# A change to a kernel

A Trainium2 kernel in raw Bass. Each change is traced through the code before it is run; then its result is given, and at the end why.

## The inputs

From the reference program:

~~~python
D_MODEL = 4096
BATCH = 1
SEQ = 256
DEPTH = 1
MLA_HEADS = 16
Q_LORA_RANK = 1024
KV_LORA_RANK = 512
QK_NOPE_DIM = 128
QK_ROPE_DIM = 64
QK_HEAD_DIM = QK_NOPE_DIM + QK_ROPE_DIM
V_HEAD_DIM = 128
MLA_WIDTH = MLA_HEADS * V_HEAD_DIM
ROPE_THETA = 10000.0
Q_BLOCK = 128
DIL_GROUPS = ((128, 1), (512, 4), (2048, 16))
N_DIL_GROUPS = 3
DSWA_HEADS_PER_GROUP = 8
DSWA_HEADS = N_DIL_GROUPS * DSWA_HEADS_PER_GROUP
DSWA_HEAD_DIM = 128
DSWA_QKV_WIDTH = DSWA_HEADS * DSWA_HEAD_DIM
DSWA_WIDTH = DSWA_HEADS_PER_GROUP * DSWA_HEAD_DIM
REL_BUCKETS = 32
REL_MAX_DISTANCE = 1024
DEEPNORM_ALPHA = (2.0 * DEPTH) ** 0.25
DEEPNORM_BETA = (8.0 * DEPTH) ** -0.25
LN_EPS = 1e-5
RMS_EPS = 1e-6
NEG_INF = -1e30
IN_SPLITS = (
    Q_LORA_RANK,
    KV_LORA_RANK + QK_ROPE_DIM,
    DSWA_QKV_WIDTH,
    DSWA_QKV_WIDTH,
    DSWA_QKV_WIDTH,
    MLA_WIDTH,
    DSWA_WIDTH,
    D_MODEL,
    D_MODEL,
)
IN_WIDTH = sum(IN_SPLITS)
DSWA_V_START = IN_OFFSETS[3]
~~~

The reference program's inputs, by name, type and shape:

~~~text
x: float32 [1, 256, 4096]
emb_ln_g: float32 [4096]
emb_ln_b: float32 [4096]
rel_bias: float32 [32, 24]
w_in: float32 [1, 4096, 22080]
q_a_norm_g: float32 [1, 1024]
w_q_b: float32 [1, 1024, 3072]
kv_a_norm_g: float32 [1, 512]
w_kv_b: float32 [1, 512, 4096]
w_o_mla: float32 [1, 2048, 4096]
w_o_dswa: float32 [1, 1024, 4096]
w_out: float32 [1, 4096, 4096]
ln_g: float32 [1, 4096]
ln_b: float32 [1, 4096]
~~~

## The kernel

This version passes the check below. Parts that the changes do not touch are left out, as marked.

~~~python
import numpy as np
from contextlib import ExitStack, contextmanager
import concourse.bass as bass
from concourse import mybir
F32 = mybir.dt.float32
F32R = mybir.dt.float32r
ALU = mybir.AluOpType
ACT = mybir.ActivationFunctionType
AX = mybir.AxisListType
P = 128
D = 4096
SEQ = 256
TT = SEQ // P
Q_RANK, KV_RANK = 1024, 512
MLA_HEADS, NOPE, ROPE, HD = 16, 128, 64, 128
QHD = NOPE + ROPE
MLA_W = MLA_HEADS * HD
GROUPS = ((128, 1), (512, 4), (2048, 16))
NG, GH = len(GROUPS), 8
DS_W = GH * HD
QKV_W = NG * DS_W
# ... lines 22 to 26 left out
COL_KVA = COL_QA + Q_RANK
COL_DQ = COL_KVA + KV_RANK + ROPE
COL_DK = COL_DQ + QKV_W
COL_DV = COL_DK + QKV_W
COL_GM = COL_DV + QKV_W
COL_GD = COL_GM + MLA_W
COL_RM = COL_GD + DS_W
COL_RD = COL_RM + D
# ... lines 35 to 38 left out
CW = 512
RING = 4
XPARTS = D // CW
AHEAD = 3
Z_CUTS = (0, 2, 4, 8, 16, 24, 32)
WARM = 3
# ... lines 45 to 65 stand in the diff
    return g + sevens_before(g)
def pair_loads(p):
    return [(0, 2, BLOCK_COLS[2 * p])] if BLOCK_COLS[2 * p + 1] == BLOCK_COLS[2 * p] + CW else \
        [(i, 1, BLOCK_COLS[2 * p + i]) for i in range(2)]
# ... lines 70 to 84 left out
    both = np.stack([np.concatenate([cos, cos], -1), np.concatenate([-sin, sin], -1)], 0)
# ... lines 86 to 100 left out
class Chunk:
    def __init__(self, w, col, per, left, slots, kt, width, side):
        self.w, self.col, self.per, self.left = w, col, per, left
        self.slots, self.kt, self.width, self.side = slots, kt, width, side
class Section:
    def __init__(self, name, turns, chunks):
        self.name, self.turns, self.chunks = name, turns, chunks
        self.per_slot, self.per_chunk = sum(c.slots for c in chunks), len(chunks)
def sections():
    def full(col, per, side, w="in"):
        return Chunk(w, col, per, "h", KT // 2, 2, CW, side)
    def unit(u, per, side):
# ... lines 113 to 125 stand in the diff
                + [Chunk("in", COL_KVA + half * n, 0, "h", KT // 2, 2, half, s) for n, s in ((0, "qa0"), (1, "kva0"))]
                + [full(COL_QA + CW, 0, "kva1")]),
        Section("gates", None,
                [full(COL_GM, 0, "qa1")]),
        Section("unit0", None, unit(0, 0, "gm0")),
        Section("mla", 6, unit(1, 1, "mla")),
# ... lines 132 to 146 stand in the diff
    ]
    slot = chunk = 0
    for s in out:
        s.slot0, s.chunk0 = slot, chunk
# ... lines 151 to 155 left out
SECTIONS, NSLOTS, NCHUNKS = sections()
SEC = {s.name: s for s in SECTIONS}
def at(i, per, base):
    return base if i is None else i * per + base
# ... lines 160 to 168 left out
    for ci, c in enumerate(section.chunks):
# ... lines 170 to 172 left out
class Steps:
    def __init__(self, engine, sem):
        self.engine, self.sem, self.n, self.i, self.per = engine, sem, 0, None, 0
    def enter(self, i, per):
        self.i, self.per, self.base = i, per, self.n
    def leave(self, turns_):
        if self.i is not None:
            assert self.n - self.base == self.per, (self.sem, self.n - self.base)
            self.n = self.base + self.per * turns_
            self.i = None
    def done(self, ins):
        ins.then_inc(self.sem, 1)
# ... lines 185 to 191 stand in the diff
LAST_STORES = tuple((t, first, n) for t in range(TT) for first, n in ((0, 1), (1, 2), (3, 2), (5, 2), (7, 1)))
ROWS_LO = 32
ROWS = ROWS_LO + 3
# ... lines 195 to 200 left out
def program(nc, x, emb_g, emb_b, rel_bias, w_in, qa_g, w_qb, kva_g, w_kvb, w_om, w_od, w_out, ln_g, ln_b, out):
    ident_c = nc.inline_tensor(np.eye(P, dtype=np.float32), name="identity_const").ap()
    rope_c = nc.inline_tensor(rope_table(), name="rope_const").ap()
# ... lines 204 to 209 stand in the diff
        base = (nc.sbuf_base + 31) // 32 * 32
        OPER = base
        RINGS = OPER + 64 * K
        R_A = RINGS + 48 * K
        R_B = R_A + 32 * K
        R_C = R_B + 16 * K
        SMALL = R_C + 32 * K
        def sb(name, at_, shape, dt=F32):
            return nc.alloc_sbuf_tensor_at(name, shape, dt, offset=at_).ap()
# ... lines 219 to 255 left out
        a_sb = sb("a_sb", R_C, [P, TT, CW])
# ... lines 257 to 260 left out
        gate_sb = sb("gate_sb", R_C + 28 * K, [P, TT, CW])
# ... lines 262 to 265 left out
        ident = sb("ident", o, [P, P])
# ... lines 267 to 277 left out
        TAIL = o + 3328
# ... lines 279 to 290 left out
        probs = sb("probs", TAIL + 4 * K, [P, 2, TT, SEQ])
        k_sb = sb("k_sb", TAIL + 4 * K, [P, TT, 2, HD])
        probsT = sb("probsT", TAIL + 8 * K, [P, 2, TT, SEQ])
        qrope = sb("qrope", R_C + 31 * K, [P, TT, 2, ROPE])
        bias_sb = sb("bias_sb", TAIL, [P, 2, TT * SEQ])
# ... lines 296 to 304 stand in the diff
        emb_rows = [sb(f"emb_rows{n}", TAIL + (4 + 4 * n) * K, [P, 2, CW]) for n in range(2)]
        assert TAIL + 12 * K <= nc.sbuf_usable_end, (TAIL + 12 * K, nc.sbuf_usable_end)
        acc = [ctx.enter_context(nc.psum_tensor(f"acc{n}", [P, TT, CW], F32)) for n in range(2)]
        BK = [ctx.enter_context(nc.psum_tensor(f"bank{n}", [P, CW], F32)) for n in range(4)]
        bA, bB, bC, bD = BK
        def sem(name):
            return ctx.enter_context(nc.semaphore(name))
        w_loaded = [sem(f"w_loaded{n}") for n in range(RING)]
        w_hi_ready, w_lo_ready, slot_done, acc_free = (sem(n) for n in ("w_hi_ready", "w_lo_ready", "slot_done", "acc_free"))
        x_loaded = [sem(f"x_loaded{n}") for n in range(XPARTS)]
        consts_loaded, bias_in = sem("consts_loaded"), sem("bias_in")
        vector_step, pool_step, sqrt_ready, var_ready = (sem(n) for n in ("vector_step", "pool_step", "sqrt_ready", "var_ready"))
        gains_ps, gains_ready = sem("gains_ps"), sem("gains_ready")
        z_ready, hT_ps, hT_hi, hT_val, hT_lo = (sem(n) for n in ("z_ready", "hT_ps", "hT_hi", "hT_val", "hT_lo"))
        rows_ps, rows_ready, rows_ready2, rows_stored = (sem(n) for n in ("rows_ps", "rows_ready", "rows_ready2", "rows_stored"))
        sumsq_ready, normed, nT_ps, nT_hi, nT_val, nT_lo = (sem(n) for n in ("sumsq_ready", "normed", "nT_ps", "nT_hi", "nT_val", "nT_lo"))
        kpe_roped, kpe_ps, kpe_hi_ready, kpe_lo_ready = (sem(n) for n in ("kpe_roped", "kpe_ps", "kpe_hi_ready", "kpe_lo_ready"))
        gate_sig, gm_loaded, gm_gated = sem("gate_sig"), sem("gm_loaded"), sem("gm_gated")
        (q_evac, q_roped, qnT_ps, qpT_ps, knT_ps, qn_hi_ready, qp_hi_ready, kn_hi_ready, qk_lo_ready, scores, negmax, probs_ready,
         probsT_ps, probsT0, probsT1, o_ps, gated_ready, gT_ps, am_hi_ready, am_lo_ready) = (
            sem(n) for n in ("q_evac", "q_roped", "qnT_ps", "qpT_ps", "knT_ps", "qn_hi_ready", "qp_hi_ready", "kn_hi_ready",
                             "qk_lo_ready", "scores", "negmax", "probs_ready", "probsT_ps", "probsT0", "probsT1", "o_ps",
                             "gated_ready", "gT_ps", "am_hi_ready", "am_lo_ready"))
        (dT_ps, dTA_ready, dTB_ready, dscores, dnegmax, dprobs_ready, dprobsT_ps, dprobsT_ready, do_ps, do_ready,
         mdiff_ready, mexp_ready, mix_ready, bT_ps, b_hi_ready, b_lo_ready) = (
# ... lines 330 to 336 stand in the diff
            sem(n) for n in ("r_sig", "merged", "mT_ps", "m_hi", "m_lo", "h_done",
                             "ln_zeroed", "ln_raw_loaded", "ln_hi", "ln_lo", "last_ps", "last_taken", "shift_ready", "shift_ps",
# ... lines 339 to 348 stand in the diff
        weights = {"in": w_in[0], "qb": w_qb[0], "kvb": w_kvb[0], "om": w_om[0], "od": w_od[0], "out": w_out[0]}
        left = {"h": (oper_hi, oper_lo), "qa": (qa_hi, qa_lo), "kva": (kva_hi, kva_lo), "am": (am_hi, am_lo),
                "b": (b_hi, b_lo)}
        block = ctx.enter_context(nc.Block())
# ... lines 353 to 368 left out
        def chunk_index(section, i, ci):
            return at(i, section.per_chunk, section.chunk0 + ci)
        def wait_slot_done(engine, section, i, n):
            engine.wait_ge(slot_done, at(i, section.per_slot, section.slot0 + n + 1))
        def wait_before_rewrite(engine, semaphore, section, i, n):
# ... lines 374 to 382 stand in the diff
                return [c for c, ci, j, m in slots_of(s) if m == n][0]
            if si + 1 == len(SECTIONS) or s.name == "start":
                return None
            c = SECTIONS[si + 1].chunks[0]
            assert s.turns is None or (c.kt, c.width) == (s.chunks[0].kt, s.chunks[0].width)
            return c
        @block.sync
        def _(sp):
# ... lines 391 to 394 left out
            def quad_loads():
                for g in range(NQ):
# ... lines 397 to 399 left out
                    elif g in (2, 3):
                        sp.wait_ge(slot_done, SEC["start"].per_slot - (2 if g == 2 else 0))
                    elif g >= RAWS and (g - RAWS) % QUADS == 0:
                        sp.wait_ge(quad_done, g - RAWS + 1)
                    elif g >= RAWS:
                        sp.wait_ge(raw_free, g - RAWS - (g - RAWS) // QUADS)
# ... lines 406 to 409 left out
                sp.wait_ge(quad_done, NQ - 2)
# ... lines 411 to 429 left out
        def _(pe):
# ... lines 431 to 576 left out
            def mla_side(step, unit1, head1, chunks):
# ... lines 578 to 619 left out
                elif step == 7:
                    pe.wait_ge(gated_ready, unit1)
                    for hh in range(2):
                        for t in range(TT):
# ... lines 624 to 630 stand in the diff
                        for t in range(TT):
                            h = 2 * (n % 2) + hh
                            ins = pe.transpose(bank[:, hh * SEQ + t * P:hh * SEQ + (t + 1) * P],
                                               src[:, t, h * HD:(h + 1) * HD], ident)
                    ins.then_inc(dT_ps, 1)
            def att(g, i, j, free):
                kw = SEQ if g == 0 else P
                head = lambda h: at(i, NG * QUAD, g * QUAD + h)
                if j == 1:
                    heads_T(g, i, free)
                for h in range(QUAD):
                    if j == 3 * h + 3:
                        bank = BK[h % 2]
                        if h == 0:
                            pe.wait_ge(dTA_ready, at(i, 2 * NG, 2 * g + 2))
                            pe.wait_ge(dTB_ready, at(i, 2 * NG, 2 * g + 2))
                        for t in range(TT):
                            keys = dkT[:, h, :] if g == 0 else dkT[:, h, tok(t)]
                            ins = pe.matmul(bank[:, t * kw:(t + 1) * kw], dqT[:, h, tok(t)], keys, start=True, stop=True)
                        ins.then_inc(dscores, 1)
                    if j == 3 * h + 5:
                        pe.wait_ge(dprobs_ready, head(h) + 1)
                        for t in range(TT):
                            for kt in range(kw // P):
                                ins = pe.transpose(bC[:, kt * SEQ + t * P:kt * SEQ + (t + 1) * P],
                                                   dprobs[:, t * kw + kt * P:t * kw + (kt + 1) * P], ident)
                        ins.then_inc(dprobsT_ps, 1)
                    if j == 3 * h + 6:
                        pe.wait_ge(dprobsT_ready, head(h) + 1)
                        if h == 0:
                            pe.wait_ge(dv_loaded, at(i, 16 * NG, 16 * (g + 1)))
                        for t in range(TT):
                            for kt in range(kw // P):
                                v = dv_sb[:, kt if g == 0 else t, h * HD:(h + 1) * HD]
                                ins = pe.matmul(bD[:, (h % 2) * SEQ + t * P:(h % 2) * SEQ + (t + 1) * P],
                                                dprobsT[:, kt * SEQ + t * P:kt * SEQ + (t + 1) * P], v,
                                                start=kt == 0, stop=kt == kw // P - 1)
                        ins.then_inc(do_ps, 1)
            def side(s, i, c, ci, j):
# ... lines 670 to 690 left out
                    pe.wait_ge(kpe_lo_ready, 1)
                elif c.side in ("mla", "mla_kv", "mla_last"):
                    step = j + 4 if c.side == "mla_kv" else j
# ... lines 694 to 700 stand in the diff
                    for hh in range(2):
                        for t in range(TT):
# ... lines 703 to 716 stand in the diff
            pe.wait_ge(x_loaded[XPARTS - 2], 16)
            for n in range(WARM):
                pe.matmul(bC[:, :], ident[:, :], ident.rearrange("p (a n) -> p a n", a=1).broadcast_to([P, CW // P, P]), start=True, stop=True)
            for s in SECTIONS:
                if s.name == "gates":
                    column_pairs()
                with turns(nc, pe, s) as i:
                    for c, ci, j, n in slots_of(s):
# ... lines 725 to 733 left out
                        if c.left == "b" and j == 0:
                            pe.wait_ge(b_lo_ready, GH // 2)
# ... lines 736 to 743 left out
            def shift_to_rows(t):
                pe.wait_ge(shift_ready, t + 1)
                pe.transpose(bD[0:ROWS, tok(t)], shift_cols[:, t, 0:ROWS], ident).then_inc(shift_ps, 1)
# ... lines 747 to 765 left out
        def _(act):
            act.dma_start(vecs[0:KT, :], emb_g.rearrange("(k p) -> k p", p=P)).then_inc(consts_loaded, 16)
            act.dma_start(vecs[KT:2 * KT, :], emb_b.rearrange("(k p) -> k p", p=P)).then_inc(consts_loaded, 16)
            act.dma_start(vecs[2 * KT:2 * KT + 8, :], qa_g[0].rearrange("(k p) -> k p", p=P)).then_inc(consts_loaded, 16)
            act.dma_start(vecs[2 * KT + 8:NV, :], kva_g[0].rearrange("(k p) -> k p", p=P)).then_inc(consts_loaded, 16)
            act.dma_start(ident, ident_c).then_inc(consts_loaded, 16)
            def split_hi(s, i, c, n):
                act.wait_ge(w_loaded[n % RING], at(i, s.per_slot // RING * 16, ((s.slot0 + n) // RING + 1) * 16))
# ... lines 774 to 779 left out
            def hT_pair(b):
                act.wait_ge(hT_ps, b + 1)
                for a in range(2):
# ... lines 783 to 785 left out
                    act.activation(h_val[:, k % 4, :], BK[b % 4][:, a * SEQ:(a + 1) * SEQ], ACT.Identity,
                                   scale=gains[:, k:k + 1], bias=gains[:, KT + k:KT + k + 1]).then_inc(hT_val, 1)
# ... lines 788 to 793 left out
            def t_high(n):
                act.wait_ge(t_made, n + 1)
# ... lines 796 to 808 stand in the diff
                    act.wait_ge(q_loaded[r], quad_arrivals(g))
                act.activation(q_hi[h][:, 0:4, :], q_raw[r][:, :, :], ACT.Copy).then_inc(q_hi_ready, 1)
                if is_seven(g):
                    act.activation(q_hi[h][:, 4:7, :], q_sum[sevens_before(g) % 2][:, :, :], ACT.Copy).then_inc(q_hi_ready, 1)
            def first_product_out(p):
                act.wait_ge(quad_done, p * QUADS + QUADS - 1)
                if p:
                    act.wait_ge(fourth_stored, 16 * p)
                    act.wait_ge(blocks_stored, 32 * p)
                act.activation(c_sb[0], mixed_banks(p)[0], ACT.Copy).then_inc(p1_out, 1)
            def gate_pair(p):
                for n in gated_pieces(p):
                    c = {1: c_sb[3], 2: c_sb[2], 4: c_first[:, :, :]}[n]
                    act.wait_ge(c_done, 4 * p + n)
                    act.activation(c, c, ACT.Sigmoid).then_inc(c_gated, 1)
            def column_pairs():
# ... lines 825 to 832 left out
                act.wait_ge(quad_done, NQ - 1)
# ... lines 834 to 869 left out
            def att(g, i, j):
                kw = SEQ if g == 0 else P
                if j == 2:
                    for n, (dst, bank) in enumerate(((dkT, bA), (dqT, bC))):
                        act.wait_ge(dT_ps, at(i, 4 * NG, 4 * g + 2 * n + 1))
                        act.activation(dst[:, 0:2, :], bank[:, :].rearrange("p (a b) -> p a b", a=2), ACT.Copy).then_inc(dTA_ready, 1)
                for h in range(QUAD):
                    n1 = at(i, NG * QUAD, g * QUAD + h + 1)
                    if j == 3 * h + 3:
                        act.wait_ge(dnegmax, n1)
                        for t in range(TT):
                            ins = act.activation(dprobs[:, t * kw:(t + 1) * kw], s_sb[:, t * kw:(t + 1) * kw], ACT.Exp,
                                                 bias=stat[:, 8 + t:9 + t],
                                                 accum_out=den_sb[:, g, t * QUAD + h:t * QUAD + h + 1])
                        ins.then_inc(dprobs_ready, 1)
                    if j == 3 * h + 5:
                        act.wait_ge(dprobsT_ps, n1)
                        w = kw // P * SEQ
                        act.activation(dprobsT[:, 0:w], bC[:, 0:w], ACT.Copy).then_inc(dprobsT_ready, 1)
            def side(s, i, c, ci, j, n):
# ... lines 890 to 898 left out
                elif c.side == "kva1":
                    if j == 1:
                        act.wait_ge(acc_free, 3)
# ... lines 902 to 909 left out
                elif c.side == "qa1":
                    if j == 1:
                        act.wait_ge(acc_free, 4)
# ... lines 913 to 917 left out
                    if j in (10, 12, 14):
                        k = (j - 10) // 2
                        act.wait_ge(gm_loaded, 48)
                        act.activation(gm_sig[:, k, :, :], gm_sb[:, :, (k + 1) * CW:(k + 2) * CW], ACT.Sigmoid).then_inc(gate_sig, 1)
                elif c.side == "gm0" and j == 0:
                    wait_slot_done(act, s, i, n - 1)
                    act.activation(gm_sb[:, :, 0:CW], acc[(s.chunk0 + ci - 1) % 2][:, :, :], ACT.Sigmoid).then_inc(gate_sig, 1)
                elif c.side in ("mla", "mla_kv", "mla_last"):
                    step = j + 4 if c.side == "mla_kv" else j
                    unit = i if i is not None else MLA_HEADS // 2 - (1 if c.side == "mla_last" else 2)
# ... lines 928 to 938 stand in the diff
                    if j in (8, 9):
# ... lines 940 to 950 stand in the diff
                    cols = slice((j - 6) // 2 * D // 4, ((j - 6) // 2 + 1) * D // 4)
                    act.wait_ge(ln_raw_loaded, 64)
# ... lines 953 to 966 left out
            act.dma_start(relb[BUCKETS:BUCKETS + NG, :], group_c).then_inc(bias_in, 16)
            act.dma_start(bucket_sb[:, :], bucket_c).then_inc(bias_in, 16)
            for si, s in enumerate(SECTIONS):
                if s.name == "gates":
                    column_pairs()
                with turns(nc, act, s) as i:
                    for c, ci, j, n in slots_of(s):
                        side(s, i, c, ci, j, n)
                        if s.name == "gates" and n + AHEAD == RING - 1:
                            act.wait_ge(fourth_stored, 16 * PAIRS)
# ... lines 977 to 986 left out
        def _(dve):
# ... lines 988 to 1019 left out
            def evacuate(s, i, n, pieces):
                wait_slot_done(dve, s, i, n - 1)
                for dst, src in pieces:
                    ins = dve.tensor_copy(dst, src)
                ins.then_inc(acc_free, 1)
# ... lines 1025 to 1122 left out
            def silu(dst, src, sigmoids):
                dve.wait_ge(gate_sig, sigmoids)
                dve.tensor_tensor(dst, dst, src, ALU.mult).then_inc(acc_free, 1)
# ... lines 1126 to 1174 left out
            def att(g, s, i, j):
                kw = SEQ if g == 0 else P
                if j == 2:
                    for n, (dst, bank) in enumerate(((dkT, bB), (dqT, bD))):
                        dve.wait_ge(dT_ps, at(i, 4 * NG, 4 * g + 2 * n + 2))
                        dve.tensor_copy(dst[:, 2:4, :], bank[:, :].rearrange("p (a b) -> p a b", a=2)).then_inc(dTB_ready, 1)
                for h in range(QUAD):
                    head = g * QUAD + h
                    n1 = at(i, NG * QUAD, head + 1)
                    if j == 3 * h + 6:
                        dve.wait_ge(do_ps, n1)
                        dve.tensor_copy(o_sb[:, g, :, h, :], bD[:, (h % 2) * SEQ:(h % 2 + 1) * SEQ].rearrange(
                            "p (t d) -> p t d", t=TT)).then_inc(do_ready, 1)
                for h in range(QUAD):
                    head = g * QUAD + h
                    n1 = at(i, NG * QUAD, head + 1)
                    if j == 3 * h + 3:
                        dve.wait_ge(dscores, n1)
                        dve.wait_ge(bias_loaded[head % 2], at(i, bias_arrivals(NG * QUAD - 2 + head % 2), bias_arrivals(head)))
                        y = s_sb[:, 0:TT * kw].rearrange("p (t k) -> p t k", t=TT)
                        if g == 0:
                            b = bias_sb[:, h % 2, :].rearrange("p (t k) -> p t k", t=TT)[:, :, ::-1]
                        else:
                            b = bias_sb[:, h % 2, P - 1::-1].rearrange("p (a k) -> p a k", a=1).broadcast_to([P, TT, P])
                        steps.done(dve.scalar_tensor_tensor(
                            out=y, in0=BK[h % 2][:, 0:TT * kw].rearrange("p (t k) -> p t k", t=TT),
                            scalar=DS_SCALE, in1=b, op0=ALU.mult, op1=ALU.add))
                        steps.wait()
                        m = m_sb[:, g, :].rearrange("p (t h) -> p t h", t=TT)[:, :, h]
                        steps.done(dve.tensor_reduce(m, y, AX.X, ALU.max))
                        steps.wait()
                        dve.tensor_scalar(stat[:, 8:10], m, -1.0, None, ALU.mult).then_inc(dnegmax, 1)
            def side(s, i, c, ci, j, n):
                prev = acc[(s.chunk0 + ci - 1) % 2]
# ... lines 1209 to 1234 left out
                elif c.side == "qa0":
                    if j == 0:
                        evacuate(s, i, n, [(qa_sb[:, :, 0:CW], prev[:, :, :])])
                    if j == 2:
                        half = (ROWLEN + 1) // 2
                        dve.wait_ge(rows_ps, 1)
                        dve.tensor_copy(rowsb[:, half:ROWLEN], bB[0:NG * GH, 0:ROWLEN - half]).then_inc(rows_ready2, 1)
                elif c.side == "qa1":
# ... lines 1243 to 1248 left out
                    if j in (11, 13, 15):
                        k = (j - 11) // 2
                        dst = gm_sb[:, :, (k + 1) * CW:(k + 2) * CW]
                        dve.wait_ge(gate_sig, k + 1)
                        dve.tensor_tensor(dst, dst, gm_sig[:, k, :, :], ALU.mult).then_inc(gm_gated, 1)
# ... lines 1254 to 1259 left out
                elif c.side in ("mla", "mla_kv", "mla_last"):
# ... lines 1261 to 1264 left out
                    cols = lambda first, w: bass.ds(i * 2 * w + first, w) if i is not None \
                        else slice(unit * 2 * w + first, unit * 2 * w + first + w)
                    heads = bass.ds(i * 2, 2) if i is not None else slice(2 * unit, 2 * unit + 2)
                    mla_side(step, unit + 1, unit * 2 + 1, lambda t, hh: gm_sb[:, t, cols(hh * HD, HD)],
                             am_hi[:, heads, :], am_lo[:, heads, :])
# ... lines 1270 to 1298 stand in the diff
                        rows_again(None, 0, (j - 8) // 2)
                elif c.side[:3] == "fin" and j in (8, 10):
                    rows_again(i, int(c.side[3]) + 1, (j - 8) // 2)
# ... lines 1302 to 1316 left out
            def rows_again(i, block0, t):
                cols = bass.ds(i * (2 * CW) + block0 * CW, CW) if i is not None else slice(block0 * CW, (block0 + 1) * CW)
                g, b = emb_rows[block0 % 2][:, 0, :], emb_rows[block0 % 2][:, 1, :]
                if t == 0:
                    dve.wait_ge(x_again[block0 % 2], at(i, 16, 16 * (block0 // 2 + 1)))
                    dve.wait_ge(emb_loaded[block0 % 2], at(i, 32, 32 * (block0 // 2 + 1)))
# ... lines 1323 to 1330 left out
            def residual(s, i, n, block0, prev):
                dve.wait_ge(slot_done, at(i, s.per_slot, s.slot0 + n))
                blocks = SEC["out"].per_chunk
                dve.wait_ge(h_done, at(i, blocks, block0 + 1))
                cols = bass.ds(i * (blocks * CW) + block0 * CW, CW) if i is not None else slice(block0 * CW, (block0 + 1) * CW)
                y = resid[:, :, cols]
                dve.scalar_tensor_tensor(out=y, in0=y, scalar=ALPHA, in1=prev[:, :, :], op0=ALU.mult,
                                         op1=ALU.add).then_inc(acc_free, 1)
                dve.wait_ge(acc_free, at(i, blocks, SEC["out0"].chunk0 + block0 + 1))
# ... lines 1340 to 1343 left out
            def scale_by_gain(block0, cols, loaded):
                dve.wait_ge(ln_g_loaded[block0 % 2], loaded)
# ... lines 1346 to 1354 stand in the diff
                    steps.wait()
                    for g in range(NG):
                        ins = dve.tensor_tensor(wgt[:, g], m_sb[:, g], big_m, ALU.subtract)
                    ins.then_inc(mdiff_ready, 1)
                elif j == 1:
                    dve.wait_ge(mexp_ready, at(i, 1, 1))
                    steps.done(dve.tensor_tensor(den_sb, den_sb, wgt, ALU.mult))
                    steps.wait()
                    steps.done(dve.tensor_tensor(big_m, den_sb[:, 0], den_sb[:, 1], ALU.add))
                    steps.wait()
                    steps.done(dve.tensor_tensor(big_m, big_m, den_sb[:, 2], ALU.add))
                    steps.wait()
                    steps.done(dve.reciprocal(big_m, big_m))
                    steps.wait()
                    for g in range(NG):
                        ins = dve.tensor_tensor(wgt[:, g], wgt[:, g], big_m, ALU.mult)
                    steps.done(ins)
                    steps.wait()
                elif j in (2, 3, 4):
                    g = j - 2
                    o = o_sb[:, g].rearrange("p t h d -> p (t h) d")
                    w = wgt[:, g].rearrange("p (a b) -> p a b", b=1).broadcast_to([P, TT * QUAD, HD])
                    steps.done(dve.tensor_tensor(o, o, w, ALU.mult))
                    steps.wait()
                elif j in (5, 6):
                    g = j - 4
                    steps.done(dve.tensor_tensor(o_sb[:, 0], o_sb[:, 0], o_sb[:, g], ALU.add))
                    steps.wait()
                elif j == 7:
                    dve.tensor_tensor(o_sb[:, 0], o_sb[:, 0], gate_sb.rearrange("p t (h d) -> p t h d", h=QUAD),
                                      ALU.mult).then_inc(mix_ready, 1)
                elif j in (8, 9):
                    dve.wait_ge(b_hi_ready, at(i, 2, j - 7))
                    heads = bass.ds(i * QUAD + 2 * (j - 8), 2)
                    dve.tensor_tensor(b_lo[:, heads, :], BK[j - 8][:, :].rearrange("p (a b) -> p a b", a=2),
                                      b_hi[:, heads, :].bitcast(F32), ALU.subtract).then_inc(b_lo_ready, 1)
# ... lines 1391 to 1481 left out
        def _(pool):
# ... lines 1483 to 1516 left out
            for p in range(PAIRS):
                dst = blocks_d[2 * p:2 * p + 2].rearrange("i p t n -> p i t n")
                for n, (piece, c) in enumerate(((dst[:, 1, 1, :], c_sb[3]), (dst[:, 1, 0, :], c_sb[2]), (dst[:, 0, :, :], c_first[:, :, :]))):
                    if (1, 2, 4)[n] in gated_pieces(p):
                        pool.wait_ge(c_gated, gated_before(p) + n + 1)
                    else:
                        pool.wait_ge(c_done, 4 * p + (1, 2, 4)[n])
                    pool.dma_start(piece, c).then_inc(blocks_stored if n else fourth_stored, 16)
            pool.wait_ge(fourth_stored, 16 * PAIRS)
            pool.wait_ge(blocks_stored, 32 * PAIRS)
            pool.wait_ge(quad_done, NQ)
            for k in range(3):
                pool.dma_start(gm_sb[:, :, (k + 1) * CW:(k + 2) * CW], blocks_d[GM_BLOCK + k]).then_inc(gm_loaded, 16)
            pool.wait_ge(rows_stored, 16)
            shape = [P, TT, 2, ROPE]
            for n, (turns_, chunks0) in enumerate(((None, SEC["unit0"].chunk0 + 1), (6, SEC["mla"].chunk0 + 1), (None, SEC["mla7"].chunk0 + 1))):
                def one(i):
                    pool.wait_ge(acc_free, at(i, 2, chunks0))
# ... lines 1535 to 1537 left out
                else:
                    with pool.Fori(0, turns_) as i:
                        steps.enter(i, POOL_STEPS["mla"])
# ... lines 1541 to 1546 stand in the diff
                    load_bias(quad, g * QUAD + h)
                    if h == 1:
                        if u:
                            pool.wait_ge(do_ps, QUAD * u)
# ... lines 1551 to 1570 stand in the diff
            pool.wait_ge(mT_ps, D // (2 * P))
            pool.memset(ln_raw[:, :], 0.0).then_inc(ln_zeroed, 1)
            for n in range(D // CW):
                cols = slice(n * CW, (n + 1) * CW)
                pool.wait_ge(slot_done, first + (KT // 2) * n)
# ... lines 1576 to 1581 left out
                pool.wait_ge(slot_done, first + (KT // 2) * n + 3)
                pool.dma_start(ln_g_row[:, cols], ln_g[0:1, cols].broadcast_to([P, CW])).then_inc(ln_g_loaded[n % 2], 16)
                if n == 2:
                    pool.wait_ge(ln_zeroed, 1)
                    for at_ in (0, ROWS_LO):
                        pool.dma_start(ln_raw[at_:at_ + 2, :], ln_g[0:1, :].broadcast_to([2, D])).then_inc(ln_raw_loaded, 16)
                        pool.dma_start(ln_raw[at_ + 2:at_ + 3, :], ln_b[0:1, :]).then_inc(ln_raw_loaded, 16)
def kernel(x, emb_ln_g, emb_ln_b, rel_bias, w_in, q_a_norm_g, w_q_b, kv_a_norm_g, w_kv_b, w_o_mla, w_o_dswa, w_out,
# ... lines 1590 to 1597 left out
    for name, value in given.items():
        a = np.ascontiguousarray(value)
        arrays[f"in_{name}"] = a
        args.append(nc.dram_tensor(f"in_{name}", a.shape, mybir.dt.from_np(a.dtype), kind="ExternalInput").ap())
# ... lines 1602 to 1604 left out
~~~

## The check

Each version is built for the chip and then run in the instruction-level simulator with its race detector on. The run must end, and the outputs must be finite and agree with the reference within bounds. A version can fail by a data race, a semaphore race, a deadlock, NaN or inf, wrong values, a read of memory that it has not written, or a refusal by the build. The simulator fills memory that was never written with NaN and refuses most reads of bytes that still belong to an earlier tile.

## Change 1, to the kernel above

~~~diff
--- before.py
+++ after.py
@@ -45,21 +45,25 @@
 KT = D // P
 QUAD = CW // HD
 UNIT_Q = 2 * QHD
-KV_PAIRS, OTHER_PAIRS, GATE_PAIRS = 6, 2, 7
+KV_PAIRS, OTHER_PAIRS, GATE_PAIRS = 6, 4, 7
 PAIRS = KV_PAIRS + OTHER_PAIRS + GATE_PAIRS
 QUADS = KT // 2
-BLOCK_COLS = [COL_DK + CW * n for n in range(2 * KV_PAIRS)] + [COL_GM + CW, COL_GM + 2 * CW, COL_GM + 3 * CW, COL_RD + 7 * CW] \
-    + [COL_RM + CW + CW * n for n in range(2 * GATE_PAIRS)]
-K_BLOCK, V_BLOCK, GM_BLOCK = 0, KV_PAIRS, 2 * KV_PAIRS
-RM_BLOCK = GM_BLOCK + 2 * OTHER_PAIRS
-RD_BLOCKS = [RM_BLOCK + GATE_PAIRS + n for n in range(GATE_PAIRS)] + [GM_BLOCK + 3]
+BLOCK_COLS = [COL_DK + CW * n for n in range(2 * KV_PAIRS)] + [COL_DQ + 4 * CW, COL_DQ + 5 * CW, COL_GD, COL_GD + CW] \
+    + [COL_GM + CW, COL_GM + 2 * CW, COL_GM + 3 * CW, COL_RD + 7 * CW] \
+    + [COL_RM + CW * n for n in range(8)] + [COL_RD + CW * n for n in range(1, 7)]
+K_BLOCK, V_BLOCK, DQ_BLOCK, GD_BLOCK, GM_BLOCK, RM_BLOCK = 0, KV_PAIRS, 2 * KV_PAIRS, 2 * KV_PAIRS + 2, 2 * KV_PAIRS + 4, 2 * KV_PAIRS + 8
+RD_BLOCKS = [None] + [RM_BLOCK + 7 + n for n in range(1, 7)] + [GM_BLOCK + 3]
+QUADS = KT // 2
 SEVEN = tuple(range(2, QUADS - 1, 2))
 NQ = PAIRS * QUADS
 RAWS, HIS = 4, 3
 def is_seven(g):
     return g % QUADS in SEVEN
 def hi_buffer(g):
-    return 0 if g == 0 else (g + 1) % HIS
+    return (0, 2)[g] if g < 2 else (g - NQ + 1) % HIS
+def hi_user_before(g):
+    users = [n for n in range(max(0, g - 2 * HIS), g) if hi_buffer(n) == hi_buffer(g)]
+    return users[-1] if users else None
 def sevens_before(g):
     return sum(is_seven(n) for n in range(g))
 def splits_before(g):
@@ -113,13 +117,10 @@
         return [Chunk("qb", UNIT_Q * u, per * UNIT_Q, "qa", 4, 2, UNIT_Q, side),
                 Chunk("kvb", CW * u, per * CW, "kva", 4, 1, CW, side + "_kv")]
     half = (KV_RANK + ROPE) // 2
-    body = []
-    for g in range(NG):
-        c = g * DS_W
-        if g:
-            body.append(full(COL_DQ + c, CW, f"att{g - 1}"))
-    body.append(full(COL_GD, CW, f"att{NG - 1}"))
-    body.append(full(COL_DQ + CW, COL_RM - (COL_DQ + CW), "mix"))
+    def mla_out(n, per, side):
+        return Chunk("om", CW * n, per, "am", MLA_W // (2 * P), 2, CW, side)
+    body = [full(COL_DQ + 2 * CW, CW, "att0")] + [mla_out(n, 4 * CW, ("att1", "att1b", "att2", "att2b")[n]) for n in range(4)]
+    body.append(full(COL_DQ + CW, COL_RD - (COL_DQ + CW), "mix"))
     out = [
         Section("start", None,
                 [full(COL_QA, 0, "hT")]
@@ -132,15 +133,7 @@
         Section("mla7", None, unit(7, 0, "mla")),
         Section("dq0", None, [full(COL_DQ, 0, "mla_last")]),
         Section("dswa", 2, body),
-        Section("merge0", None, [
-            Chunk("om", 0, 0, "am", 8, 2, CW, "rm"),
-            Chunk("od", 0, 0, "b", 4, 2, CW, "ym")]),
-        Section("merge", 6, [
-            Chunk("om", CW, CW, "am", 8, 2, CW, "yd"),
-            Chunk("od", CW, CW, "b", 4, 2, CW, "ym")]),
-        Section("merge7", None, [
-            Chunk("om", 7 * CW, 0, "am", 8, 2, CW, "yd6"),
-            Chunk("od", 7 * CW, 0, "b", 4, 2, CW, "ym")]),
+        Section("merge", None, [Chunk("od", CW * n, 0, "b", 4, 2, CW, f"yd{n - 1}" if n else "rd0") for n in range(D // CW)]),
         Section("out0", None, [full(0, 0, "yd_last", "out")]),
         Section("out", 3, [full(CW, 2 * CW, "fin0", "out"), full(2 * CW, 2 * CW, "fin1", "out")]),
         Section("out7", None, [full(7 * CW, 0, "fin6", "out")]),
@@ -185,7 +178,7 @@
         self.n += 1
     def wait(self):
         self.engine.wait_ge(self.sem, at(self.i, self.per, self.n))
-VECTOR_STEPS = {"mla": 3, "dswa": 36, "out": 8}
+VECTOR_STEPS = {"mla": 3, "dswa": 37, "out": 8}
 POOL_STEPS = {"mla": 2}
 T_STEPS = (("qa0", 6), ("qa0", 10), ("qa0", 14), ("kva0", 4), ("kva0", 8), ("kva0", 12), ("kva1", 12))
 LAST_BLOCKS = D // CW
@@ -204,6 +197,7 @@
     bucket_c = nc.inline_tensor(bucket_table(), name="bucket_const").ap()
     group_c = nc.inline_tensor(np.repeat(np.eye(NG, dtype=np.float32), GH, axis=1), name="group_const").ap()
     blocks_d = nc.dram_tensor("pair_blocks", (2 * PAIRS, P, TT, CW), F32).ap()
+    gated_mla_d = nc.dram_tensor("gated_mla", (D // CW, P, TT, CW), F32).ap()
     bias_rows_d = nc.dram_tensor("bias_rows", (NG * GH, PITCH), F32).ap()
     with ExitStack() as ctx:
         K = 1024
@@ -296,9 +290,9 @@
         s_sb = sb("s_sb", TAIL + 4 * K, [P, TT * SEQ])
         dprobs = sb("dprobs", TAIL + 6 * K, [P, TT * SEQ])
         dprobsT = sb("dprobsT", TAIL + 8 * K, [P, TT * SEQ])
-        sig_m = sb("sig_m", TAIL, [P, TT, CW])
+        stage = [sb(f"stage{n}", R_B + (4 + 8 * n) * K, [P, TT, CW]) for n in range(2)]
         sig_d = sb("sig_d", TAIL + 4 * K, [P, TT, CW])
-        ym = sb("ym", TAIL + 8 * K, [P, TT, CW])
+        ym = [sb(f"ym{n}", TAIL + (8 - 8 * n) * K, [P, TT, CW]) for n in range(2)]
         ybn = sb("ybn", TAIL + 512, [P, TT, D // CW, 6])
         shift_cols = sb("shift_cols", TAIL + K, [P, TT, 2 * ROWS_LO])
         shift_rows = sb("shift_rows", TAIL + 2 * K, [ROWS, SEQ], F32R)
@@ -330,7 +324,9 @@
             sem(n) for n in ("dT_ps", "dTA_ready", "dTB_ready", "dscores", "dnegmax", "dprobs_ready", "dprobsT_ps",
                              "dprobsT_ready", "do_ps", "do_ready", "mdiff_ready", "mexp_ready", "mix_ready", "bT_ps",
                              "b_hi_ready", "b_lo_ready"))
-        dk_loaded, dv_loaded = sem("dk_loaded"), sem("dv_loaded")
+        dk_loaded, dv_loaded, dq_loaded, gd_loaded, ym_stored = (
+            sem(n) for n in ("dk_loaded", "dv_loaded", "dq_loaded", "gd_loaded", "ym_stored"))
+        sig_m_loaded, ym_loaded = ([sem(f"{name}{n}") for n in range(2)] for name in ("sig_m_loaded", "ym_loaded"))
         bias_loaded = [sem(f"bias_loaded{n}") for n in range(2)]
         (r_sig, merged, mT_ps, m_hi, m_lo, h_done, ln_zeroed, ln_raw_loaded, ln_hi, ln_lo,
          last_ps, last_taken, shift_ready, shift_ps, shift_rows_ready, offsets_ps, y_done, stored) = (
@@ -339,10 +335,10 @@
                              "shift_rows_ready", "offsets_ps", "y_done", "stored"))
         q_loaded = [sem(f"q_loaded{n}") for n in range(RAWS)]
         (t_step, t_made, t_hi_ready, t_lo_ready, sum_step, sums_ready, q_hi_ready, q_lo_ready, quad_done, p1_out, u_done, c_done,
-         c_gated, blocks_stored, fourth_stored, raw_free, sig_m_loaded, sig_d_loaded) = (
+         c_gated, blocks_stored, fourth_stored, raw_free, sig_d_loaded) = (
             sem(n) for n in ("t_step", "t_made", "t_hi_ready", "t_lo_ready", "sum_step", "sums_ready", "q_hi_ready", "q_lo_ready",
                              "quad_done", "p1_out", "u_done", "c_done", "c_gated", "blocks_stored", "fourth_stored", "raw_free",
-                             "sig_m_loaded", "sig_d_loaded"))
+                             "sig_d_loaded"))
         emb_loaded, x_again, ln_g_loaded = ([sem(f"{name}{n}") for n in range(2)] for name in ("emb_loaded", "x_again", "ln_g_loaded"))
         x_rows = x[0].rearrange("(p t) d -> p t d", t=TT)
         out_rows = out[0].rearrange("(p t) d -> p t d", t=TT)
@@ -374,9 +370,9 @@
             if i is not None or section.slot0 + n >= RING:
                 engine.wait_ge(semaphore, at(i, section.per_slot, section.slot0 + n - RING + 1))
         def merge_block(i, c):
-            return 0 if i is not None else {"yd6": 6, "yd_last": 7}[c.side]
+            return 7 if c.side == "yd_last" else int(c.side[2:])
         def merged_tiles(i, c, j):
-            return bass.ds(i * 4 + 2 * (j - 2), 2) if i is not None else slice(4 * merge_block(i, c) + 2 * (j - 2), 4 * merge_block(i, c) + 2 * (j - 1))
+            return slice(4 * merge_block(i, c) + 2 * (j - 2), 4 * merge_block(i, c) + 2 * (j - 1))
         def chunk_ahead(si, n):
             s = SECTIONS[si]
             if n < s.per_slot:
@@ -624,7 +620,10 @@
                             ins = pe.transpose(bA[:, hh * SEQ + t * P:hh * SEQ + (t + 1) * P], gated[:, t, hh, :], ident)
                     ins.then_inc(gT_ps, 1)
             def heads_T(g, i, free):
-                pe.wait_ge(acc_free, free)
+                if g == NG - 1:
+                    pe.wait_ge(dq_loaded, at(i, 16, 16))
+                else:
+                    pe.wait_ge(acc_free, free)
                 pe.wait_ge(dk_loaded, at(i, 16 * NG, 16 * (g + 1)))
                 for n, (src, bank) in enumerate(((dk_sb, bA), (dk_sb, bB), (a_sb, bC), (a_sb, bD))):
                     for hh in range(2):
@@ -694,7 +693,7 @@
                     unit = i if i is not None else MLA_HEADS // 2 - (1 if c.side == "mla_last" else 2)
                     mla_side(step, unit + 1, unit * 2 + 1, unit * 2 + SEC["mla"].chunk0)
                 elif c.side[:3] == "att":
-                    att(int(c.side[3]), i, j, chunk_index(s, i, ci))
+                    att(int(c.side[3]), i, j + (8 if c.side[4:] == "b" else 0), chunk_index(s, i, ci))
                 elif c.side == "mix" and j in (8, 9):
                     if j == 8:
                         pe.wait_ge(mix_ready, at(i, 1, 1))
@@ -703,14 +702,14 @@
                             ins = pe.transpose(BK[j - 8][:, hh * SEQ + t * P:hh * SEQ + (t + 1) * P],
                                                o_sb[:, 0, t, 2 * (j - 8) + hh, :], ident)
                     ins.then_inc(bT_ps, 1)
-                elif c.side in ("yd", "yd6", "yd_last") and j in (2, 3):
+                elif c.side[:2] == "yd" and j in (2, 3):
                     if j == 2:
-                        pe.wait_ge(merged, at(i, 1, merge_block(i, c) + 1))
+                        pe.wait_ge(merged, merge_block(i, c) + 1)
                     for hh in range(2):
                         for t in range(TT):
                             f = 2 * (j - 2) + hh
                             ins = pe.transpose(BK[j - 2][:, hh * SEQ + t * P:hh * SEQ + (t + 1) * P],
-                                               ym[:, t, f * P:(f + 1) * P], ident)
+                                               ym[merge_block(i, c) % 2][:, t, f * P:(f + 1) * P], ident)
                     ins.then_inc(mT_ps, 1)
             pe.wait_ge(consts_loaded, 80)
             pe.transpose(bD[:, 0:NV], vecs[:, :], ident[0:NV, 0:NV]).then_inc(gains_ps, 1)
@@ -796,13 +795,11 @@
                 act.activation(t_hi[:, n, :, :], t_val[:, :, :], ACT.Copy).then_inc(t_hi_ready, 1)
             def quad_high(g):
                 r, h = g % RAWS, hi_buffer(g)
-                if g >= HIS:
-                    act.wait_ge(quad_done, g - HIS + 1)
-                elif g == 1:
+                if hi_user_before(g) is not None:
+                    act.wait_ge(quad_done, hi_user_before(g) + 1)
+                elif g:
                     act.wait_ge(w_lo_ready, SEC["start"].per_slot)
                     act.wait_ge(slot_done, SEC["start"].per_slot - 1)
-                elif g == 2:
-                    act.wait_ge(quad_done, 1)
                 if is_seven(g):
                     act.wait_ge(sums_ready, sevens_before(g) + 1)
                 else:
@@ -928,11 +925,13 @@
                     heads = bass.ds(unit * 2, 2) if i is not None else slice(2 * unit, 2 * unit + 2)
                     mla_side(step, unit + 1, unit * 2 + 1, am_hi[:, heads, :])
                 elif c.side[:3] == "att":
-                    att(int(c.side[3]), i, j)
+                    att(int(c.side[3]), i, j + (8 if c.side[4:] == "b" else 0))
                 elif c.side == "mix":
                     if j == 0:
-                        wait_slot_done(act, s, i, n - 1)
-                        act.activation(gate_sb[:, :, :], acc[(s.chunk0 + ci - 1) % 2][:, :, :], ACT.Sigmoid).then_inc(gate_sig, 1)
+                        act.wait_ge(gd_loaded, at(i, 16, 16))
+                        act.activation(a_sb[:, :, :], gate_sb[:, :, :], ACT.Sigmoid).then_inc(gate_sig, 1)
+                    if j == 8:
+                        act.wait_ge(ym_stored, at(i, 64, 64))
                     if j == 1:
                         act.wait_ge(mdiff_ready, at(i, 1, 1))
                         act.activation(wgt[:, :, :], wgt[:, :, :], ACT.Exp).then_inc(mexp_ready, 1)
@@ -940,11 +939,11 @@
                         act.wait_ge(bT_ps, at(i, 2, j - 7))
                         act.activation(b_hi[:, bass.ds(i * QUAD + 2 * (j - 8), 2), :], BK[j - 8][:, :].rearrange("p (a b) -> p a b", a=2),
                                        ACT.Copy).then_inc(b_hi_ready, 1)
-                elif c.side == "rm" and j == 0:
+                elif c.side == "rd0" and j == 0:
                     wait_slot_done(act, s, i, n - 1)
-                    act.activation(sig_m, acc[(s.chunk0 + ci - 1) % 2][:, :, :], ACT.Sigmoid).then_inc(r_sig, 1)
-                elif c.side in ("yd", "yd6", "yd_last") and j in (2, 3):
-                    act.wait_ge(mT_ps, at(i, 2, 2 * merge_block(i, c) + j - 1))
+                    act.activation(sig_d, acc[(s.chunk0 + ci - 1) % 2][:, :, :], ACT.Sigmoid).then_inc(r_sig, 1)
+                elif c.side[:2] == "yd" and j in (2, 3):
+                    act.wait_ge(mT_ps, 2 * merge_block(i, c) + j - 1)
                     act.activation(oper_hi[:, merged_tiles(i, c, j), :], BK[j - 2][:, :].rearrange("p (a b) -> p a b", a=2),
                                    ACT.Copy).then_inc(m_hi, 1)
                 elif c.side == "fin6" and j in (6, 8, 10, 12):
@@ -1270,29 +1269,32 @@
                     if j == 1 and c.side == "mla_kv":
                         evacuate_q(s, i, n - 1)
                 elif c.side[:3] == "att":
+                    if j == 0 and c.side in ("att0", "att1"):
+                        evacuate(s, i, n, [(a_sb, prev[:, :, :])])
+                    elif j == 0:
+                        gated_out(s, i, n, {"att1b": 0, "att2": 1, "att2b": 2}[c.side], prev)
+                    att(int(c.side[3]), s, i, j + (8 if c.side[4:] == "b" else 0))
+                elif c.side == "mix":
                     if j == 0:
-                        evacuate(s, i, n, [(a_sb, prev[:, :, :])])
-                    att(int(c.side[3]), s, i, j)
-                elif c.side == "mix":
-                    merge_groups(s, i, j, prev)
-                elif c.side == "rm" and j == 0:
+                        gated_out(s, i, n, 3, prev)
+                    merge_groups(s, i, j)
+                elif c.side == "rd0" and j == 0:
                     dve.wait_ge(r_sig, 1)
                     dve.sem_inc(acc_free, 1)
-                elif c.side == "ym" and j == 0:
-                    wait_slot_done(dve, s, i, n - 1)
-                    if s.name != "merge0":
-                        dve.wait_ge(sig_m_loaded, at(i, 16, 16 if i is not None else 16 * GATE_PAIRS))
-                    dve.tensor_tensor(ym, prev[:, :, :], sig_m, ALU.mult).then_inc(acc_free, 1)
-                elif c.side in ("yd", "yd6", "yd_last"):
+                elif c.side[:2] == "yd":
                     if j == 0:
+                        block = merge_block(i, c)
+                        y = ym[block % 2]
                         wait_slot_done(dve, s, i, n - 1)
-                        dve.wait_ge(sig_d_loaded, at(i, 16, 16 * (merge_block(i, c) + 1)))
+                        if block:
+                            dve.wait_ge(sig_d_loaded, 16 * block)
                         dve.tensor_tensor(sig_d, prev[:, :, :], sig_d, ALU.mult).then_inc(acc_free, 1)
+                        dve.wait_ge(ym_loaded[block % 2], 16 * (block // 2 + 1))
                         dve.wait_ge(acc_free, free1)
-                        dve.tensor_tensor(ym, ym, sig_d, ALU.add).then_inc(merged, 1)
+                        dve.tensor_tensor(y, y, sig_d, ALU.add).then_inc(merged, 1)
                     if j in (2, 3):
                         k = merged_tiles(i, c, j)
-                        dve.wait_ge(m_hi, at(i, 2, 2 * merge_block(i, c) + j - 1))
+                        dve.wait_ge(m_hi, 2 * merge_block(i, c) + j - 1)
                         dve.tensor_tensor(oper_lo[:, k, :], BK[j - 2][:, :].rearrange("p (a b) -> p a b", a=2),
                                           oper_hi[:, k, :].bitcast(F32), ALU.subtract).then_inc(m_lo, 1)
                     if c.side == "yd_last" and j in (8, 10):
@@ -1346,9 +1348,14 @@
                 g = ln_g_row.rearrange("p (a n) -> p a n", a=1)[:, :, cols].broadcast_to([P, TT, CW])
                 steps.wait()
                 steps.done(dve.tensor_tensor(resid[:, :, cols], resid[:, :, cols], g, ALU.mult))
-            def merge_groups(s, i, j, prev):
+            def gated_out(s, i, n, m, prev):
+                wait_slot_done(dve, s, i, n - 1)
+                dve.wait_ge(sig_m_loaded[m % 2], at(i, 32, 16 * (m // 2 + 1)))
+                dve.tensor_tensor(stage[m % 2], prev[:, :, :], stage[m % 2], ALU.mult).then_inc(acc_free, 1)
+            def merge_groups(s, i, j):
                 if j == 0:
-                    silu(gate_sb[:, :, :], prev[:, :, :], at(i, 1, 5))
+                    dve.wait_ge(gate_sig, at(i, 1, 5))
+                    steps.done(dve.tensor_tensor(gate_sb[:, :, :], gate_sb[:, :, :], a_sb[:, :, :], ALU.mult))
                     steps.done(dve.tensor_tensor(big_m, m_sb[:, 0], m_sb[:, 1], ALU.max))
                     steps.wait()
                     steps.done(dve.tensor_tensor(big_m, big_m, m_sb[:, 2], ALU.max))
@@ -1541,6 +1548,16 @@
                         one(i)
                     steps.leave(turns_)
             pool.wait_ge(am_lo_ready, MLA_HEADS // 2)
+            def load_sig_m(n):
+                if n < D // CW:
+                    pool.dma_start(stage[n % 2][:, :, :], blocks_d[RM_BLOCK + n]).then_inc(sig_m_loaded[n % 2], 16)
+            def store_gated(n):
+                pool.wait_ge(acc_free, SEC["dswa"].chunk0 + SEC["dswa"].per_chunk * (n // 4) + n % 4 + 2)
+                pool.dma_start(gated_mla_d[n], stage[n % 2][:, :, :]).then_inc(ym_stored, 16)
+                pool.wait_ge(ym_stored, 16 * (n + 1))
+                load_sig_m(n + 2)
+            load_sig_m(0)
+            load_sig_m(1)
             units = [(quad, g) for quad in range(GH // QUAD) for g in range(NG)]
             for u, (quad, g) in enumerate(units):
                 for h in range(QUAD):
@@ -1551,20 +1568,34 @@
                         pool.dma_start(dv_sb[:, :, :], blocks_d[V_BLOCK + 2 * g + quad]).then_inc(dv_loaded, 16)
                     if h == 1 and g == 0:
                         if quad:
+                            store_gated(3)
                             pool.wait_ge(mix_ready, quad)
                         pool.dma_start(dk_sb[:, :, :], blocks_d[K_BLOCK + quad]).then_inc(dk_loaded, 16)
                     if h == 2 and g + 1 < NG:
                         pool.wait_ge(dT_ps, 4 * u + 2)
                         pool.dma_start(dk_sb[:, :, :], blocks_d[K_BLOCK + 2 * (g + 1) + quad]).then_inc(dk_loaded, 16)
-            pool.wait_ge(mix_ready, GH // QUAD)
-            for n in range(D // CW):
-                if n:
-                    pool.wait_ge(merged, n)
+                    if h == 2 and g == 1:
+                        pool.wait_ge(dT_ps, 4 * u + 4)
+                        pool.dma_start(a_sb[:, :, :], blocks_d[DQ_BLOCK + quad]).then_inc(dq_loaded, 16)
+                    if h == 3 and g == 1:
+                        store_gated(4 * quad)
+                    if h == 1 and g == 2:
+                        store_gated(4 * quad + 1)
+                    if h == 2 and g == 2:
+                        pool.wait_ge(dT_ps, 4 * u + 4)
+                        pool.dma_start(gate_sb[:, :, :], blocks_d[GD_BLOCK + quad]).then_inc(gd_loaded, 16)
+                    if h == 3 and g == 2:
+                        store_gated(4 * quad + 2)
+            store_gated(7)
+            pool.wait_ge(do_ps, QUAD * len(units))
+            for n in range(2):
+                pool.dma_start(ym[n][:, :, :], gated_mla_d[n]).then_inc(ym_loaded[n], 16)
+            for n in range(1, D // CW):
+                pool.wait_ge(merged, n)
                 pool.dma_start(sig_d[:, :, :], blocks_d[RD_BLOCKS[n]]).then_inc(sig_d_loaded, 16)
-                if n == GATE_PAIRS:
-                    break
-                pool.wait_ge(acc_free, SEC["merge0"].chunk0 + 2 * n + 1)
-                pool.dma_start(sig_m[:, :, :], blocks_d[RM_BLOCK + n]).then_inc(sig_m_loaded, 16)
+                if n + 1 < D // CW:
+                    pool.wait_ge(mT_ps, 2 * n)
+                    pool.dma_start(ym[(n + 1) % 2][:, :, :], gated_mla_d[n + 1]).then_inc(ym_loaded[(n + 1) % 2], 16)
             first = SEC["out0"].slot0
             pool.wait_ge(m_lo, KT // 2 - 2)
             pool.wait_ge(merged, D // CW)
~~~

### Trace

1. The diff, in order.
- Constants: OTHER_PAIRS 2 to 4, BLOCK_COLS and block bases rewritten, `hi_buffer` re-aligned, `hi_user_before` added.
- `body`: dswa becomes att0, att1, att1b, att2, att2b, mix. `om` products move into it, and merge becomes eight `od` chunks.
- VECTOR_STEPS dswa 37; DRAM `gated_mla_d` added.
- `stage[0..1]` in R_B replaces `sig_m`; `ym` becomes two buffers.
- Semaphores dq_loaded, gd_loaded, ym_stored, sig_m_loaded[2], ym_loaded[2].
- PE: `heads_T` wait split, att offset 8, yd transposes from `ym[block % 2]`.
- ACT: quad_high waits, the mix sigmoid into a_sb, the ym_stored wait, rd0.
- DVE: gated_out, merge_groups, yd.
- Pool: load_sig_m, store_gated, dq, gd and ym loads.

2. Blocks: 12+4+4+8+6 = 34 = 2*17. GM_BLOCK 16 and RM_BLOCK 20. RD block n is 20+7+n: n=1 gives 28, the first after eight RM blocks; n=6 gives 33, the last. RD 7 is block 19. DQ blocks 12 and 13 hold COL_DQ+4*CW and +5*CW, group 2 for the two quads. The indices agree. `gated_pieces` is left out, so which pieces it gates cannot be read.

3. hi_buffer: NQ = 272. g=0 gives 0, g=1 gives 2, g=2 gives (2-271)%3 = 1, g=3 gives 2, g=4 gives 0, g=271 gives 0. Users before: g=3 finds g=1, g=4 finds g=0; g=1 and g=2 find none and take the start waits. The rotation is covered on ACT.

4. Do the chunk counts hold? dswa slots are 16+4*8+16 = 64, a multiple of RING. Per turn acc_free rises at j 0 of all six chunks. om0 is evacuated at att1b, giving chunk0+2; `store_gated(0)` waits n%4+2 = 2. om3 is evacuated at mix, chunk0+5, matching n=3. For n=4, 6+2 is right. The mix chunk reads COL_DQ+CW at i=0 and COL_RD at i=1, which rd0 takes. Counts agree.

5. Steps: attention 3*4*2 = 24. merge_groups has 3 at j 0 (the gate product and two max), 5 at j 1, 3 at j 2 to 4, 2 at j 5 and 6. The sum is 37, as declared.

6. Staging: is `stage` rewritten too soon or waited for ever? Loads 0 and 1 come first; store n ends with `pool.wait_ge(ym_stored, 16 * (n + 1))`, then load n+2. At i=0, m=2 needs sig_m_loaded[0] = 32, from load 2 after store 0. At i=1, m=0 needs 48, from load 4 after store 2. ACT at mix j 8 waits 64, then 128. Store 3 is issued at u=3, h=1 before the mix_ready wait and needs only acc_free from mix j 0; its preceding do_ps 12 comes from att2b. Store 7 follows the loop. No cycle appears. Stage spans R_B+4..8K and R_B+12..16K; the R_B tenants are left out, though the waits match upper halves of b_hi and b_lo.

7. Late buffers: ym[0] is TAIL+8K, ym[1] is TAIL, sig_d is TAIL+4K. ym loads follow do_ps 24, after the last dprobsT read and bias use. Reload n+1 waits mT_ps 2n, the transposes of block n-1. sig_d reload waits merged n. The first rd0 write to sig_d follows the last dprobs transposes, which ACT itself awaited. Closed.

8. a_sb and gate_sb: the dq load waits dT_ps 4u+4, the last read of the group 1 queries. The gd load waits dT_ps of group 2, and before it pool has seen mix_ready for the prior turn. ACT then writes a_sb at mix j 0 after dprobsT_ps waits that lie after all group 2 head transposes. Safe.

9. The removed wait in `heads_T`. For g = 2 it now has `pe.wait_ge(dq_loaded, at(i, 16, 16))` in place of `pe.wait_ge(acc_free, free)`. What did acc_free carry besides a_sb? heads_T transposes into bA, bB, bC, bD at att2 j 1. Last uses in group 1:
- bA and bB: scores of h=2, 3, read by DVE at or before logical j 12. The h=3 probabilities depend on dnegmax, and PE waited dprobs_ready at j 14. Ordered.
- bC: ACT copies it, and PE waited dprobsT_ready at j 15. Ordered.
- bD: at j 15 PE runs the h=3 product and increments do_ps; DVE then does `dve.wait_ge(do_ps, n1)` and `dve.tensor_copy(o_sb[:, g, :, h, :], bD[...])`, incrementing do_ready. PE's att never waits do_ready.

In the old code DVE incremented acc_free at the next group's j 0, after this copy in its stream, and PE waited for that.

10. Does another wait cover bD? dq_loaded is issued by pool at u=1, h=2 after dT_ps 8, long before j 15. dk_loaded 48 is issued at the same point after dT_ps 6. Neither depends on the h=3 copy. The accumulator reuse wait for att2 (chunk index chunk0+3, buffer shared with chunk0+1) needs only chunk0+2, given at att1b j 0, logical 8. Split weights run AHEAD = 3 slots: the low part for att2 j 1 belongs to the DVE turn at att1b j 6. The copy is in the turn at att1b j 7, one later. So that path does not cover it by count either, though PE's own slot lines (725 to 733) and DVE's loop are left out.

11. Are the accesses the same bank and quadrants? The copy reads bD[:, 256:512] on 128 partitions; the fourth transpose set writes bD[:, 0:512] from dqT heads 2 and 3. The bytes overlap. The Trainium skill's PSUM page says a TensorE write and a VectorE read of one bank and quadrant must be kept apart by a semaphore, and that the hardware does not arbitrate. Around two slots of matmuls normally lie between, but that is time, not an edge. It recurs in both dswa turns. For g = 1 and g = 0 the acc_free wait remains and closes the same question.

12. Weighing: counts, steps, staging and block indices close; the left-out `gated_pieces` and R_B layout remain unknown. The one place met without an edge is PE's group 2 transposes into bD against DVE's h=3 copy of group 1. A detector that follows semaphore edges would be expected to report it in the first dswa turn, before any output is compared. A hidden wait in PE's slot loop is the main way it could still be ordered.

Verdict before the run: it fails with a data race (chance of passing: 27 in 100).

### Result

The version failed with a data race.

~~~text
PsumBankConflict: PSUM bank conflict (core 0): PE WRITE(bank3) and the earlier DVE READ(bank3) both use PSUM bank 7, partitions 0-31, and nothing orders them: the earlier instruction is DVE instruction #1448 and engine PE is only synchronized with DVE instructions through #1447.
Prior Instruction I-18811 : DVE TensorCopy wait:S[do_ps]>=R[DVE_tmp_18676] out=[dt.float32@o_sb_101_set+1408:[[3072, 128], [512, 2], [1, 128]]] in=[dt.float32@bank3_set+256:[[512, 128], [1, 256]]]  update:S[do_ready]++1
Current Instruction I-11192 :  PE Matmult out=[dt.float32@bank3_set:[[512, 128], [1, 128]]] in=[dt.float32@ident_106_set:[[128, 128], [1, 128]], dt.float32@a_sb_97_set+256:[[1024, 128], [1, 128]]] start_tensor_calc=True stop_tensor_calc=True is_transpose=True tile_size=(128, 128) tile_position=(0, 0) 
~~~

## Trying a fix

Step 9 found this fault. The PE write to bank3 (bD) is the first group 2 `a_sb` transpose there. DVE #1448 is the copy from bank3+256 that increments `do_ready`, one beyond #1447. PE must wait for `do_ready` at 8 plus 12 per turn.

~~~diff
--- before.py
+++ after.py
@@ -623,4 +623,5 @@
                 if g == NG - 1:
                     pe.wait_ge(dq_loaded, at(i, 16, 16))
+                    pe.wait_ge(do_ready, at(i, NG * QUAD, g * QUAD))
                 else:
                     pe.wait_ge(acc_free, free)
~~~

DVE increments `do_ready` once per head, so 8 in the first turn and 20 in the second include the h=3 copy of group 1. That copy needs only PE's earlier `do_ps`, so no cycle appears. The bA, bB and bC uses are already ordered. The remaining risk is a later fault that this stop hid: the R_B staging, the second turn, or the merge buffers beside tenants whose lines are left out. Chance of passing: 77 in 100.

The patched version passed the check.

The run confirms that the edge from the copy to the transposes is enough for the simulator's check; the patched version was not run on a chip. This cures the fault: `do_ready` counts the copies themselves. Nothing of the change is given up but the overlap of the group 2 transposes with that copy. The line also runs in the second turn, with count 20. Groups 0 and 1 keep `acc_free`. The staging and merge risks in the forecast did not show.

## Why change 1 failed

Before the change PE's wait for `acc_free` in `heads_T` protected these lines: DVE raised that count at j 0 of the next group, later in its stream than the copy out of bD. The rule that decides is the Trainium skill's PSUM page: two engines on one bank and quadrant need a semaphore between them, since the hardware does not arbitrate. A chip is exposed if timing brings the accesses together; not run.

The trace in hindsight. The forecast was right. Steps 9 and 10 decided it: they asked what the removed wait also protected and rejected the other edges. The message has PE synchronized up to the DVE instruction just before the copy, which fits step 10's "one later"; PE's slot lines are left out, so the wait that gave PE that count cannot be read here.

Step 11 is wrong in "from dqT heads 2 and 3": the fourth set reads `a_sb`, heads 2 and 3; dqT is filled from the banks afterwards. The verdict does not depend on it.

The failing run stopped at its first report, whose message names no turn, so it did not show that the fault recurs in both turns. Step 2 left `gated_pieces` open and step 6 the R_B layout; the patched version keeps both unchanged and passes, so they break nothing in the simulator.

To carry over. When a wait is dropped because its operand now arrives by another route, list every bank or buffer that the following instructions write, and find or add an ordering, direct or through other waits, that covers the last access of each by another engine. Here `acc_free` guarded bD as well as `a_sb`.
